# A change to a kernel

A Trainium2 kernel in Tile for eight cores. Each change is traced through the code before it is run; then its result is given, and at the end why.

## The inputs

From the reference program:

~~~python
D_MODEL = 1024
BATCH = 1
SEQ = 512
DEPTH = 2
CHUNK = 64
N_META = 16
N_A_LAYERS = DEPTH // 2
N_B_LAYERS = DEPTH - N_A_LAYERS
CONV_W = 3
HEAD_DIM = 64
N_HEADS = D_MODEL // (2 * HEAD_DIM)
ROT_DIM = HEAD_DIM // 4
ROPE_THETA = 500000.0
Q_BLOCK = 128
N_GROUPS = 4
EXPERTS_PER_GROUP = 8
N_EXPERTS = N_GROUPS * EXPERTS_PER_GROUP
TOP_K = 2
D_EXPERT = 512
ROW_BLOCK = 128
EPS = 1e-6
kernel_name = "yoco_shortconv_diffattn_hiermoe"
_drawn_inputs = setup_float32
def setup_float32(seed: int = 0) -> dict:
    key = jax.random.key(0)
    ks = jax.random.split(key, 24)
    d, f, e = D_MODEL, D_EXPERT, N_EXPERTS
    nrm = lambda k, shp, s: jax.random.normal(k, shp, jnp.float32) * s
    gain = lambda k, shp: 1.0 + 0.02 * jax.random.normal(k, shp, jnp.float32)
    return {
        "x": jax.random.normal(ks[0], (BATCH, SEQ, d), jnp.float32),
        "meta_tokens": nrm(ks[1], (N_META, d), 1.0),
        "a_norm": gain(ks[2], (N_A_LAYERS, d)),
        "a_w_in": nrm(ks[3], (N_A_LAYERS, d, 3 * d), d ** -0.5),
        "a_conv": nrm(ks[4], (N_A_LAYERS, CONV_W, d), CONV_W ** -0.5),
        "a_w_out": nrm(ks[5], (N_A_LAYERS, d, d), d ** -0.5),
        "kv_norm": gain(ks[6], (d,)),
        "w_kv": nrm(ks[7], (d, 2 * d), d ** -0.5),
        "b_norm": gain(ks[8], (N_B_LAYERS, d)),
        "b_w_q": nrm(ks[9], (N_B_LAYERS, d, d), d ** -0.5),
        "b_lambda": nrm(ks[10], (N_B_LAYERS, 4, HEAD_DIM), 0.1),
        "b_subln": gain(ks[11], (N_B_LAYERS, 2 * HEAD_DIM)),
        "b_w_out": nrm(ks[12], (N_B_LAYERS, d, d), d ** -0.5),
        "ffn_norm": gain(ks[13], (DEPTH, d)),
        "r_group": nrm(ks[14], (DEPTH, d, N_GROUPS), d ** -0.5),
        "r_group_b": nrm(ks[15], (DEPTH, N_GROUPS), 0.01),
        "r_expert": nrm(ks[16], (DEPTH, d, e), d ** -0.5),
        "r_expert_b": nrm(ks[17], (DEPTH, e), 0.01),
        "e_gate": nrm(ks[18], (DEPTH, e, d, f), d ** -0.5),
        "e_up": nrm(ks[19], (DEPTH, e, d, f), d ** -0.5),
        "e_down": nrm(ks[20], (DEPTH, e, f, d), f ** -0.5),
        "final_norm": gain(ks[21], (d,)),
    }
def setup_float32(seed=0):
    import zlib
    import numpy as np
    out = dict(_drawn_inputs(seed))
    spreads = {}
    factors = {'b_norm': 3.684,
     'b_subln': 4.117,
     'r_group_b': 8.0,
     'r_expert_b': 3.019,
     'final_norm': 2.749}
    for name, (base, spread) in spreads.items():
        noise = np.random.default_rng([zlib.crc32(name.encode()), seed]).standard_normal(out[name].shape)
        drawn = base * np.exp(spread * noise) if base else spread * noise
        out[name] = __import__('jax').numpy.asarray(drawn.astype(out[name].dtype))
    for name, factor in factors.items():
        out[name] = (out[name] * factor).astype(out[name].dtype)
    return out
def setup_inputs():
    return {k: jnp.asarray(v).astype(jnp.bfloat16) for k, v in setup_float32(0).items()}
~~~

## The kernel

This version passes the check below. Parts that the changes do not touch are left out, as marked.

~~~python
import math
import numpy as np
from concourse import mybir
import concourse.bass as bass
C8 = ("core_a", "core_b", "hbm")
BF = mybir.dt.bfloat16
I32 = mybir.dt.int32
F32 = mybir.dt.float32
FR = mybir.dt.float32r
ACT = mybir.ActivationFunctionType
ALU = mybir.AluOpType
AX = mybir.AxisListType
G8 = [list(range(8))]
ENG = mybir.EngineType
EPS = 1e-6
LAM_INIT = 0.8 - 0.6 * math.exp(-0.3)
D = 1024
CAP = 64
CAPW = 64
CAPSH = 6
NPASS = (528 + CAPW - 1) >> CAPSH
def input_shard_spec():
    return {
        "e_gate": (None, C8, None, None),
        "e_up": (None, C8, None, None),
        "e_down": (None, C8, None, None),
        "b_w_q": (None, None, C8),
    }
def _rot_tables():
    inv = 500000.0 ** (-np.arange(8, dtype=np.float64) * 2.0 / 16)
    pos = np.concatenate([16 + np.arange(512), np.arange(16)]).astype(np.float64)
    ang = pos[None, :] * inv[:, None]
    cos, sin = np.zeros((32, 528), np.float32), np.zeros((32, 528), np.float32)
    for d in range(32):
        cos[d], sin[d] = np.cos(ang[d % 8]), np.sin(ang[d % 8])
    return np.ascontiguousarray(np.concatenate([cos, sin], axis=1))
def _small_tables():
    rm = np.zeros((128, 128), np.float32)
    for m in range(2):
        for d in range(8):
            rm[64 * m + d + 8, 64 * m + d] = -1.0
            rm[64 * m + d, 64 * m + d + 8] = 1.0
    ident = np.eye(128, dtype=np.float32)
    tri = np.triu(np.ones((128, 128), np.float32), 1)
    iota = np.broadcast_to(np.arange(1, CAP + 1, dtype=np.float32), (128, CAP))
    import ml_dtypes
    return np.ascontiguousarray(np.concatenate([ident, rm, tri, iota], axis=1)).astype(ml_dtypes.bfloat16)
def kernel(tc, ins, outs):
    with tc.manual_schedule(engines={ENG.PE, ENG.Activation, ENG.DVE, ENG.Pool, ENG.SP}):
        _kernel(tc, ins, outs)
def _kernel(tc, ins, outs):
    nc = tc.nc
    V, S, P, T = nc.vector, nc.scalar, nc.gpsimd, nc.tensor
    pid = nc.sync.partition_id()
    mm = T.matmul
# ... lines 56 to 58 left out
    def sync_dep(inst, other, why):
        tc.add_manual_dep(inst.ins, other.ins.name,
                          mybir.DependencyInfo(mybir.DependencyClass.Sync, mybir.DependencyReason.DATA), reason=why)
    paced = []
    fence_on = []
    def chain(inst, depth=3):
        paced.append(inst)
        if len(paced) > depth:
            sync_dep(inst, paced[-1 - depth], "pace weight loads")
        if fence_on:
            sync_dep(inst, fence_on.pop(), "weights after exchange")
    def fence(inst):
        fence_on.clear()
        fence_on.append(inst)
    import contextlib
    right = contextlib.ExitStack()
    def right_pool(name):
        return right.enter_context(tc.sbuf_pool(name=name, bufs=1, side="right", reuse_waits="tile"))
# ... lines 77 to 79 left out
    with right, cp as cp, wp as wp, st as st:
        class Exchange:
            def __init__(self, outsl, sems):
                self.cm = tc.collective(replica_groups=G8, shared_outs=outsl, sems=sems)
                self.cc = self.cm.__enter__()
                self.n = [0] * sems
                self.acq = [[] for _ in range(sems)]
            def send(self, dst, src, sem, **kw):
                self.n[sem] += self.cc.remote_dma_broadcast_einops(dst, src, remote_sem=self.cc.sems[sem], **kw)
                self.acq[sem].append(dst)
            def wait(self, acq):
                for i, a in enumerate(acq):
                    self.cc.wait_inc(self.cc.sems[i], self.n[i], acquire=a)
                self.cm.__exit__(None, None, None)
        xch = right_pool("xch")
        recv = [xch.tile([128, 8, 4, 66], BF, name=f"recv{i}") for i in range(2)]
        orv = xch.tile([128, 8, 64], BF, name="orv")
        gall = xch.tile([128, 4, 4], F32, name="gall")
        gmeta = xch.tile([16, 4], F32, name="gmeta")
        xg_cm = tc.sbuf_pool(name="xg0", bufs=1, side="right", reuse_waits="tile")
        xg = xg_cm.__enter__()
        xall0 = xg.tile([128, 4, D], BF, name="xall")
        xmeta0 = xg.tile([128, D], BF, name="xmeta")
# ... lines 103 to 105 left out
        ra0 = pa.tile([128, 8, 66], F32, name="ra0")
        ex_r = Exchange([ra0[:]], 1)
        oneb = cp.tile([128, 512], BF, name="oneb")
        V.memset(oneb[:], 1.0)
        onef = pa.tile([128, 128], F32, name="onef")
        V.memset(onef[:], 1.0)
        epst = cp.tile([128, 1], F32, name="epst")
        V.memset(epst[:], EPS)
        def warm(ps, n, cols=512):
            for _ in range(n):
                mm(ps[:, 0:cols], oneb[:, 0:128], oneb[:, 0:cols], start=True, stop=True)
        xt = pa.tile([128, 5, D], BF, name="xt")
        tab = cp.tile([128, 384 + CAP], BF, name="tab")
        va = pa.tile([8, 128], BF, name="va")
        vecs = pa.tile([64, 128], BF, name="vecs")
        win = pa.tile([128, 8, 3, 128], BF, name="win")
        xo = pa.tile([66, D], BF, name="xo")
# ... lines 123 to 126 left out
        S.dma_start(out=tab[:], in_=tab_d[:, :])
        nc.sync.dma_start(out=xo[0:64, :], in_=ins["x"][0, bass.ds(pid * 64, 64), :])
        S.dma_start(out=xt[:, 0:2, :], in_=ins["x"][0, 0:256].rearrange("(q p) d -> p q d", p=128))
        nc.sync.dma_start(out=xo[64:66, :], in_=ins["meta_tokens"][bass.ds(pid * 2, 2), :])
        S.dma_start(out=va[:], in_=ins["a_norm"][0].rearrange("(k p) -> k p", p=128))
        nc.sync.dma_start(out=xt[:, 2:4, :], in_=ins["x"][0, 256:512].rearrange("(q p) d -> p q d", p=128))
        S.dma_start(out=xt[0:16, 4, :], in_=ins["meta_tokens"][:, :])
# ... lines 134 to 139 left out
        P.dma_start(out=vecs[51:52, :], in_=ins["b_subln"][0:1, :])
        wgt = wp.tile([128, 4, 8, 512], BF, name="wg")
        wut = wp.tile([128, 4, 8, 512], BF, name="wu")
        wdt = wp.tile([128, 4, 4, D], BF, name="wd")
        wout = [w[:, 3].rearrange("p a b -> p (a b)").rearrange("p (k d) -> p k d", k=4) for w in (wgt, wut)]
        wov = ins["a_w_out"][0].rearrange("(k p) d -> p k d", p=128)
        wrb = cp.tile([128, 2, 8, 36], BF, name="wrb")
        rb = cp.tile([66, 2, 36], BF, name="rb")
        lamb = cp.tile([128, 4, 64], BF, name="lamb")
        def load_router(l):
            nc.sync.dma_start(out=wrb[:, l, :, 0:4], in_=ins["r_group"][l].rearrange("(k p) g -> p k g", p=128))
            nc.sync.dma_start(out=wrb[:, l, :, 4:36], in_=ins["r_expert"][l].rearrange("(k p) g -> p k g", p=128))
            nc.sync.dma_start(out=rb[:, l, 0:4], in_=ins["r_group_b"][l:l + 1, :].broadcast_to([66, 4]))
            nc.sync.dma_start(out=rb[:, l, 4:36], in_=ins["r_expert_b"][l:l + 1, :].broadcast_to([66, 32]))
        def expert_pieces(l):
# ... lines 155 to 170 left out
            def gen():
                for pr in range(2):
                    for e in (2 * pr, 2 * pr + 1):
                        yield from load(e, "e_gate")
                        yield from load(e, "e_up")
                    for e in (2 * pr, 2 * pr + 1):
                        yield from load(e, "e_down")
                for hh in range(2):
                    for e in (2, 3):
                        t, src = halves[e]
                        c = slice(512 * hh, 512 * hh + 512)
                        yield lambda t=t, src=src, c=c: chain(nc.sync.dma_start(out=t[:, :, c], in_=src[:, :, c]))
            return tiles, gen()
        def issue(g, n):
            for _ in range(n):
                f = next(g, None)
                if f is None:
                    return
                f()
# ... lines 190 to 192 left out
        winr = pa.tile([128, 8, 3, 128], FR, name="winr")
        vec = cp.tile([128, 64], F32, name="vec")
        xoT = pa.tile([128, 8, 66], F32, name="xoT")
        h0 = st.tile([128, 8, 66], F32, name="h0")
        h1 = st.tile([128, 8, 66], F32, name="h1")
        h2 = st.tile([128, 8, 64], F32, name="h2")
        h3 = st.tile([128, 8, 64], F32, name="h3")
        with tc.psum_pool(name="psA", bufs=5, reuse_waits="tile") as tpp, tc.psum_pool(name="psA1", bufs=1, reuse_waits="tile") as spp:
            wps = spp.tile([128, 512], F32, name="wps")
            warm(wps, 12)
            ms = pa.tile([66, 1], F32, name="ms")
            junk = pa.tile([66, D], BF, name="junk")
            diag = pa.tile([66, 66], F32, name="diag")
            rown = pa.tile([128, 66], F32, name="rown")
# ... lines 207 to 209 left out
            pv = spp.tile([128, 512], BF, name="pv")
            T.transpose(pv[:, 0:8], va[:], idb[0:8, 0:8])
            ga = pa.tile([128, 8], F32, name="ga")
            V.tensor_copy(ga[:], pv[:, 0:8])
            V.tensor_scalar(diag[:], idf[0:66, 0:66], ms[:], None, ALU.mult)
            rp = spp.tile([128, 512], F32, name="rp")
# ... lines 216 to 218 left out
            xT = pa.tile([128, 8, 528], FR, name="xT")
            for s in (0, 2, 1):
                P.tensor_copy(winr[:, :, s, :], win[:, :, s, :])
            for k in range(8):
                tp = tpp.tile([128, 528], BF, name="tp")
# ... lines 224 to 236 left out
        zr = pa.tile([128, 8, 2, 66], BF, name="zr")
        zrv = zr[:].rearrange("p r t c -> p r (t c)")
        ex_z = Exchange([zrv], 1)
        with tc.psum_pool(name="psA2", bufs=1, reuse_waits="tile") as ipp:
            ip = {(hf, s): ipp.tile([128, 512], F32, name=f"ip{hf}{s}") for hf in range(2) for s in range(3)}
            def inproj(s, hf, k):
                o, nn = (0, 272) if hf == 0 else (272, 256)
                mm(ip[(hf, s)][:, 0:nn], winr[:, k, s, :], xT[:, k, o:o + nn], start=k == 0, stop=k == 7)
            R = pa.tile([128, 528], F32, name="R")
            R2 = pa.tile([128, 528], F32, name="R2")
# ... lines 247 to 250 left out
            cu = pa.tile([128, 2 + 528], FR, name="cu")
            P.tensor_scalar(cu[:, 0:2], idf[:, 0:2], 0.0, None, ALU.mult)
            zc = pa.tile([128, 8, 2, 66], BF, name="zc")
            bR = pa.tile([128, 528], F32, name="bR")
            z = pa.tile([128, 528], F32, name="z")
            tt = pa.tile([128, 528], F32, name="tt")
            dcw = pa.tile([128, 3, 128], FR, name="dcw")
            def hv(a, hf):
                return a[:, 0:272] if hf == 0 else a[:, 272:528]
            def front(hf):
# ... lines 261 to 264 left out
                if hf == 0:
                    pv = ipp.tile([128, 512], BF, name="pv2")
# ... lines 267 to 305 left out
            rmr = cp.tile([128, 128], FR, name="rmr")
            fence(P.tensor_copy(rmr[:], tab[:, 128:256]))
            issue(eg0, 6)
            for kk in range(2):
                op = ipp.tile([128, 512], BF, name="pv2")
                for k in range(4):
                    T.transpose(op[:, 66 * k:66 * k + 66], xo[:, 128 * (4 * kk + k):128 * (4 * kk + k) + 128], idb[0:66, 0:66])
                S.copy(xoT[:, 4 * kk:4 * kk + 4, :].rearrange("p a b -> p (a b)"), op[:, 0:264])
            warm(ip[(0, 2)], 8)
        g_kv, g_b, g_f0, g_f1, g_fin = [vec[:, 8 * i:8 * i + 8] for i in range(1, 6)]
        trib = tab[:, 256:384]
        iob = tab[:, 384:384 + CAP]
        wr = cp.tile([128, 2, 8, 36], FR, name="wr")
# ... lines 319 to 321 left out
        with tc.psum_pool(name="psB", bufs=1, reuse_waits="tile") as pb:
            for t in range(2):
                mp = pb.tile([128, 512], F32, name=f"mp{t}")
                for dl in range(4):
                    db = 4 * t + dl
                    for r in range(8):
                        for hl in range(2):
                            i = mm(mp[:, 66 * dl:66 * dl + 66], wout[r // 4][:, r % 4, 128 * db:128 * db + 128], zr[:, r, hl, :],
                                   start=(r == 0 and hl == 0), stop=(r == 7 and hl == 1))
                V.tensor_tensor(h0[:, 4 * t:4 * t + 4, :], mp[:, 0:264].rearrange("p (a b) -> p a b", b=66),
# ... lines 332 to 335 left out
        wqb = wa.tile([128, 8, 128], BF, name="wqb")
        wkb = wa.tile([128, 8, 2, 128], BF, name="wkb")
        wo = wa.tile([128, 8, D], BF, name="wo")
        rot = wa.tile([128, 1056], F32, name="rot")
        wqr = wa.tile([128, 8, 128], FR, name="wqr")
        wkr = wa.tile([128, 8, 2, 128], FR, name="wkr")
        def att_loads():
            kvv = ins["w_kv"].rearrange("(k p) (s c) -> p k s c", p=128, s=2)
            chain(nc.sync.dma_start(out=wqb[:], in_=ins["b_w_q"][0].rearrange("(k p) c -> p k c", p=128)))
            for s in range(2):
                chain(nc.sync.dma_start(out=wkb[:, :, s, :], in_=kvv[:, :, s, bass.ds(pid * 128, 128)]))
        def att_loads2():
            load_router(1)
            P.memset(rot[:, 0:528], 1.0)
            P.memset(rot[:, 528:1056], 0.0)
            for m in range(2):
                nc.sync.dma_start(out=rot[64 * m:64 * m + 16, :], in_=rot_d[16 * m:16 * m + 16, :])
            nc.sync.dma_start(out=lamb[:], in_=ins["b_lambda"][:, :, :].rearrange("o a b -> o (a b)").broadcast_to([128, 256]).rearrange("p (a b) -> p a b", a=4))
        gq8 = cp.tile([128, 8], F32, name="gq8")
        gsub = cp.tile([128, 1], F32, name="gsub")
        lpr = cp.tile([128, 2, 64], F32, name="lpr")
        lsum = cp.tile([128, 2], F32, name="lsum")
        lam = cp.tile([128, 1], F32, name="lam")
        def att_prep():
            P.tensor_scalar(gq8[:], g_b, 0.125, None, ALU.mult)
            P.tensor_scalar(gsub[:], vec[:, 51:52], 1.0 - LAM_INIT, None, ALU.mult)
        def att_scale():
            V.tensor_tensor(wkr[:, :, 0, :], wkb[:, :, 0, :], g_kv.unsqueeze(2).broadcast_to([128, 8, 128]), ALU.mult)
            V.tensor_tensor(wqr[:], wqb[:], gq8[:].unsqueeze(2).broadcast_to([128, 8, 128]), ALU.mult)
            for s in range(1, 2):
                V.tensor_tensor(wkr[:, :, s, :], wkb[:, :, s, :], g_kv.unsqueeze(2).broadcast_to([128, 8, 128]), ALU.mult)
        def lam_prep():
            lv = lamb[:].rearrange("p (a b) c -> p a b c", a=2)
            V.tensor_tensor(lpr[:], lv[:, :, 0, :], lv[:, :, 1, :], ALU.mult)
            V.tensor_reduce(lsum[:], lpr[:], AX.X, ALU.add)
            S.activation(lsum[:], lsum[:], ACT.Exp)
            P.tensor_tensor(wr[:, 1], wrb[:, 1], g_f1.unsqueeze(2).broadcast_to([128, 8, 36]), ALU.mult)
            V.tensor_tensor(lam[:], lsum[:, 1:2], lsum[:, 0:1], ALU.subtract)
            V.tensor_scalar(lam[:], lam[:], -LAM_INIT, None, ALU.add)
        def bc_tok(ap, nt, nb=8):
            return ap.unsqueeze(1).broadcast_to([128, nb, nt])
        def bc_g(ap, nt, nb=8):
            return ap.unsqueeze(2).broadcast_to([128, nb, nt])
        def moe(l, hT, nt, g, ew, hout, ex, xall, xmeta, hook_fence, hook_mid, hook_free, hook_next, hook_sum):
            meta = nt == 66
            nq = 5 if meta else 4
            with tc.sbuf_pool(name=f"moe{l}", bufs=1) as mp_:
                pay = mp_.tile([66, D], BF, name="pay")
                mkz = mp_.tile([128, 1], F32, name="mkz")
                gat = mp_.tile([66, 32], F32, name="gat")
                gx = mp_.tile([128, 5, 4], F32, name="gx")
                if meta:
                    P.memset(gx[:, 4, :], 0.0)
                with tc.psum_pool(name=f"psC{l}", bufs=1, reuse_waits="tile") as pc, tc.sbuf_pool(name=f"rt{l}", bufs=1, reuse_waits="tile") as rt:
                    hr = rt.tile([128, 8, nt], FR, name="hr")
                    sq = rt.tile([128, 8, nt], BF, name="sq")
                    hb = rt.tile([128, 8, nt], BF, name="hb")
                    lp = pc.tile([128, 512], F32, name="lp")
                    mp = pc.tile([128, 512], F32, name="mp")
                    tp = pc.tile([128, 1024], BF, name="tpp")
                    wps = pc.tile([128, 512], F32, name="wps")
                    for t in range(2):
                        ks = slice(4 * t, 4 * t + 4)
                        S.activation(sq[:, ks], hT[:, ks, 0:nt], ACT.Square)
                        V.tensor_tensor(hb[:, ks], hT[:, ks, 0:nt], bc_g(g[:, ks], nt, 4), ALU.mult)
                        S.copy(hr[:, ks], hT[:, ks, 0:nt])
# ... lines 402 to 407 left out
                    rs = mp_.tile([66, 1], F32, name="rs")
                    S.activation(rs[0:nt], mp[0:nt, 0:1], ACT.Ln, bias=epst[0:nt], scale=1.0 / D)
                    S.activation(rs[0:nt], rs[0:nt], ACT.Exp, scale=-0.5)
                    sm = mp_.tile([66, 8], F32, name="sm")
                    L = mp_.tile([66, 36], F32, name="L")
# ... lines 413 to 418 left out
                    eg = mp_.tile([66, 4], F32, name="eg")
                    S.activation(eg[0:nt], L[0:nt, 0:4], ACT.Exp, bias=sm[0:nt, 0:1], accum_out=sm[0:nt, 1:2])
                    pen = mp_.tile([66, 4], F32, name="pen")
                    V.tensor_scalar(pen[0:nt], L[0:nt, 0:4], sm[0:nt, 0:1], 0.0, ALU.add, ALU.is_lt)
                    le = mp_.tile([66, 4, 8], F32, name="le")
# ... lines 424 to 426 left out
                    t8 = mp_.tile([66, 8], F32, name="t8")
                    V.max(t8[0:nt], lef)
                    V.tensor_scalar(sm[0:nt, 2:3], t8[0:nt, 0:1], -1.0, None, ALU.mult)
                    ee = mp_.tile([66, 32], F32, name="ee")
                    S.activation(ee[0:nt], lef, ACT.Exp, bias=sm[0:nt, 2:3])
                    es = mp_.tile([66, 32], F32, name="es")
# ... lines 433 to 445 left out
                    hook_fence()
                ex.wait([[xall[:]] + ([xmeta[0:16, :]] if meta else []), [gall[:]] + ([gmeta[:]] if meta else [])])
                rv = [r[:, :, :, 0:nt] if meta else r[:].rearrange("p r k t -> p (r k t)")[:, 0:2048].rearrange("p (r k t) -> p r k t", r=8, k=4) for r in recv]
                rvf = [r.rearrange("p r k t -> p r (k t)") for r in rv]
# ... lines 450 to 453 left out
                mk = mp_.tile([128, 5, 4], BF, name="mk")
                V.tensor_scalar(mk[:, 0:nq], gx[:, 0:nq], 0.0, None, ALU.is_gt)
                Sd = mp_.tile([128, 5, 4, CAP], BF, name="Sd")
                Sg = mp_.tile([128, 5, 4, CAP], BF, name="Sg")
                pos = mp_.tile([128, 5, 4], F32, name="pos")
                cnt = mp_.tile([128, 1], I32, name="cnt")
                cmx = mp_.tile([128, 1], F32, name="cmx")
                xe = mp_.tile([128, 8, 4, CAP], BF, name="xe")
                gT = mp_.tile([128, 2, 528], BF, name="gT")
                ysb = mp_.tile([128, 2, D], BF, name="ysb")
                part = mp_.tile([128, 2, 8, 4, nt], BF, name="part")
                P.memset(part[:], 0.0)
                with tc.psum_pool(name=f"psD{l}", bufs=3, reuse_waits="tile") as pd, tc.psum_pool(name=f"psE{l}", bufs=2, reuse_waits="tile") as pe, tc.psum_pool(name=f"psF{l}", bufs=1, reuse_waits="tile") as pf:
                    pp = pd.tile([128, 512], F32, name="w")
# ... lines 468 to 472 left out
                    cq = pf.tile([128, 512], F32, name="yp0")
# ... lines 474 to 484 left out
                    for db in range(8):
                        xp = pd.tile([128, 512], F32, name="w")
# ... lines 487 to 497 left out
                    def gate_up(e):
                        wg, wu = ew[(e, "e_gate")], ew[(e, "e_up")]
                        gp = pe.tile([128, 2, 4, CAP], F32, name="gp")
                        for j, w in ((0, wg), (1, wu)):
                            for fb in range(4):
                                for k in range(8):
                                    mm(gp[:, j, fb, :], w[:, k, 128 * fb:128 * fb + 128], xe[:, k, e, :], start=k == 0, stop=k == 7)
                        th = mp_.tile([128, 4, CAP], F32, name=f"th{e % 2}")
                        S.activation(th[:], gp[:, 0], ACT.Tanh, scale=0.5)
                        V.scalar_tensor_tensor(th[:], th[:], 1.0, gp[:, 0], ALU.add, ALU.mult)
                        hs[e] = mp_.tile([128, 4, CAP], BF, name=f"hb{e}")
                        V.tensor_tensor(hs[e][:], th[:], gp[:, 1], ALU.mult)
                    def gates_t():
                        for q in range(nq):
                            n = 128 if q < 4 else 16
                            tp = pd.tile([128, 512], BF, name="w")
                            for pr in range(2):
                                T.transpose(tp[:, 128 * pr:128 * pr + 128], Sg[:, q, 2 * pr:2 * pr + 2, :].rearrange("p a b -> p (a b)"), idb)
                            S.activation(gT[:, :, 128 * q:128 * q + n], tp[:, 0:256].rearrange("p (a b) -> p a b", a=2)[:, :, 0:n], ACT.Copy, scale=0.5)
                    yps = {}
                    def down_mm(pr, hh):
                        yp = yps[(pr, hh)] = pf.tile([128, 512], F32, name=f"yp{hh}")
                        for fb in range(4):
                            for ei in range(2):
                                mm(yp[64 * ei:64 * ei + 64, :], hs[2 * pr + ei][:, fb, :],
                                   ew[(2 * pr + ei, "e_down")][:, fb, 512 * hh:512 * hh + 512], start=fb == 0, stop=fb == 3)
                    def down_out(pr, hh):
                        yp, c = yps[(pr, hh)], 512 * hh
                        V.tensor_copy(ysb[:, pr, c:c + 256], yp[:, 0:256])
                        S.copy(ysb[:, pr, c + 256:c + 512], yp[:, 256:512])
                    def combine(hf):
                        for dl in range(4):
                            db = 4 * hf + dl
                            dst = part[:, hf, :, dl, 0:64].rearrange("p s (q t) -> p s q t", q=4)
                            cpn = pd.tile([128, 512], F32, name="w")
# ... lines 533 to 548 left out
                    def overflow():
                        n = nc.values_load(cnt[0:1, 0:1], min_val=0, max_val=4 * NPASS)
                        with tc.If(n > 4):
                            with tc.For_i(4, n) as i:
                                one_expert(i % 4)
                    def one_expert(e):
# ... lines 555 to 561 left out
                        with tc.For_i(0, 8) as db:
                            xp = pd.tile([128, 512], F32, name="w")
# ... lines 564 to 568 left out
                        th = mp_.tile([128, 4, CAP], F32, name="th0")
                        with tc.For_i(0, 4) as fb:
                            gp = pe.tile([128, 2, 4, CAP], F32, name="gp")
# ... lines 572 to 578 left out
                        for hh in range(2):
                            yq = pd.tile([128, 512], F32, name="w")
# ... lines 581 to 584 left out
                        for q in range(nq):
                            n = 128 if q < 4 else 16
                            tp = pd.tile([128, 512], BF, name="w")
                            T.transpose(tp[0:64, 0:128], Go[:, q], idb)
                            V.tensor_scalar(go[:, 128 * q:128 * q + n], tp[0:64, 0:n], 0.5, None, ALU.mult)
                        with tc.For_i(0, 2) as hf:
                            for dl in range(4):
                                cpn = pd.tile([128, 512], F32, name="w")
# ... lines 593 to 597 left out
                                if meta:
                                    cpm = pd.tile([128, 512], F32, name="w")
# ... lines 600 to 604 left out
                    mt = pf.tile([128, 512], F32, name="mt") if meta else None
# ... lines 606 to 608 left out
                    if meta:
# ... lines 610 to 614 left out
                        gate_up(3)
                    else:
                        gate_up(2)
                        gate_up(3)
# ... lines 619 to 622 left out
                    if meta:
                        warm(pd.tile([128, 512], F32, name="w"), 8)
# ... lines 625 to 639 left out
                with tc.psum_pool(name=f"psG{l}", bufs=1, reuse_waits="tile") as pg:
                    wps = pg.tile([128, 512], F32, name="wps")
                    sp = [pg.tile([128, 512], F32, name=f"sp{i}") for i in range(2)]
                    for i in range(2):
                        for r in range(8):
                            if i + r == 1:
                                fence(ins_)
                                hook_sum()
                            ins_ = mm(sp[i][:, 0:4 * nt], idb, rv[i][:, r].rearrange("p k t -> p (k t)"), start=r == 0, stop=r == 7)
                        if i == 0:
                            warm(wps, 4)
                        V.tensor_tensor(hout[:, 4 * i:4 * i + 4, 0:nt], sp[i][:, 0:4 * nt].rearrange("p (k t) -> p k t", t=nt), hT[:, 4 * i:4 * i + 4, 0:nt], ALU.add)
            return nx
        ew1, eg1 = expert_pieces(1)
        def f0():
            issue(eg0, 30)
            att_loads()
        def wo_loads(a=0, b=1):
            if a == 0:
                att_loads2()
            wv = ins["b_w_out"][0].rearrange("(k p) d -> p k d", p=128)
            for i in range(a, b):
                chain(nc.sync.dma_start(out=wo[:, 2 * i:2 * i + 2, :], in_=wv[:, 2 * i:2 * i + 2, :]))
        def free0():
            nonlocal xg_cm
            xg_cm.__exit__(None, None, None)
            xg_cm = tc.sbuf_pool(name="xap", bufs=1, side="right", reuse_waits="tile")
        def next0():
            p = xg_cm.__enter__()
            xa = [p.tile([128, 8, 4, 66], FR, name=f"xa{i}") for i in range(2)]
            return xa, Exchange([x[:] for x in xa], 2)
        xa, ex_a = moe(0, h0, 66, g_f0, ew0, h1, ex_x, xall0, xmeta0, f0, att_prep, free0, next0, wo_loads)
        def f1():
            issue(eg1, 30)
        with tc.sbuf_pool(name="att", bufs=1) as ap:
            xr = ap.tile([128, 8, 66], FR, name="xr")
            sqa = ap.tile([128, 8, 66], BF, name="sqa")
            rs = ap.tile([128, 66], F32, name="rsa")
            mrow = ap.tile([128, 128], BF, name="mrow")
            P.memset(mrow[:], 0.0)
            for m in range(2):
                P.memset(mrow[64 * m:64 * m + 1, 0:64], -1e30)
            with tc.psum_pool(name="psH", bufs=1, reuse_waits="tile") as ph:
                mp = ph.tile([128, 512], F32, name="ams")
                wps = ph.tile([128, 512], F32, name="wps")
                for t in range(2):
                    ks = slice(4 * t, 4 * t + 4)
                    S.activation(sqa[:, ks], h1[:, ks], ACT.Square)
                    for k in range(4 * t, 4 * t + 4):
                        mm(mp[:, 0:66], oneb[:, 0:128], sqa[:, k, :], start=k == 0, stop=k == 7)
                S.activation(rs[:], mp[:, 0:66], ACT.Ln, bias=epst[:], scale=1.0 / D)
                S.activation(rs[:], rs[:], ACT.Exp, scale=-0.5)
# ... lines 692 to 701 left out
            qT = ap.tile([128, 512], BF, name="qT")
            kT = ap.tile([128, 528], BF, name="kT")
            vt = ap.tile([128, 640], BF, name="vt")
            P.memset(vt[:, 528:640], 0.0)
            vn = ap.tile([128, 5, 128], BF, name="vn")
            qs = ap.tile([128, 512], FR, name="qs")
            ks = ap.tile([128, 528], FR, name="ks")
            t1 = ap.tile([128, 528], BF, name="t1")
            t2 = ap.tile([128, 528], BF, name="t2")
            t3 = ap.tile([128, 512], BF, name="t3")
            t4 = ap.tile([128, 512], BF, name="t4")
            ors = ap.tile([128, 512], F32, name="ors")
            with tc.psum_pool(name="psI", bufs=1, reuse_waits="tile") as pi:
                kp = pi.tile([128, 2, 512], F32, name="kp")
                vp = pi.tile([128, 2, 512], F32, name="vp")
                qp = pi.tile([128, 512], F32, name="qp")
                k2 = pi.tile([128, 512], F32, name="k2")
                q2 = pi.tile([128, 512], F32, name="q2")
                tvf = pi.tile([128, 512], F32, name="tv")
                tv = tvf[:, 0:320].bitcast(BF)
                k2m = tvf[:, 400:416]
                def proj_q(k):
                    mm(qp[:].rearrange("p (r t) -> p r t", r=8), wqr[:, k], xa[k // 4][:, :, k % 4, 0:64], start=k == 0, stop=k == 7)
                def proj_kv(ps, w, k):
                    for h in range(2):
                        i = mm(ps[:, h, 0:264].rearrange("p (r t) -> p r t", r=4), w[:, k], xa[k // 4][:, 4 * h:4 * h + 4, k % 4, :], start=k == 0, stop=k == 7)
                    return i
                def tok(ps):
                    return ps[:, :, 0:264].rearrange("p h (r t) -> p h r t", r=4)
                def split(a):
                    return a[:, 0:512].rearrange("p (h r t) -> p h r t", h=2, r=4), a[:, 512:528].rearrange("p (h r t) -> p h r t", h=2, r=4)
                def evac(fn, dst, ps, *more):
                    (d0, d1), t_ = split(dst), tok(ps)
                    fn(d0, t_[:, :, :, 0:64], *[split(m)[0] for m in more])
                    fn(d1, t_[:, :, :, 64:66], *[split(m)[1] for m in more])
# ... lines 737 to 742 left out
                for k in range(4, 8):
                    i = proj_kv(kp, wkr[:, :, 0, :], k)
                    if k == 4:
                        fence(i)
                evac(S.copy, ks, kp)
                evac(lambda o, a, b: V.tensor_tensor(o, a, b, ALU.mult), t1, kp, cosT)
                for k in range(4, 8):
                    proj_q(k)
                S.copy(qs[:], qp[:])
                mm(k2[:], rmr[:], ks[:, 0:512], start=True, stop=True)
                mm(k2m, rmr[:], ks[:, 512:528], start=True, stop=True)
                P.tensor_tensor(t3[:], qs[:].bitcast(F32), cosT[:, 0:512], ALU.mult)
                V.tensor_tensor(t2[:, 0:512], k2[:], sinT[:, 0:512], ALU.mult)
                V.tensor_tensor(t2[:, 512:528], k2m, sinT[:, 512:528], ALU.mult)
                for k in range(4, 6):
                    proj_kv(vp, wkr[:, :, 1, :], k)
                mm(q2[:], rmr[:], qs[:], start=True, stop=True)
                V.tensor_tensor(kT[:], t1[:], t2[:], ALU.add)
                V.tensor_tensor(t4[:], q2[:], sinT[:, 0:512], ALU.mult)
                V.tensor_tensor(qT[:], t3[:], t4[:], ALU.add)
                for k in range(6, 8):
                    proj_kv(vp, wkr[:, :, 1, :], k)
                evac(S.copy, vt, vp)
                issue(eg1, 8)
                wo_loads(1, 4)
                issue(eg1, 2)
                for q in range(5):
                    T.transpose(tv[:, 128 * q:128 * q + 128], vt[:, 128 * q:128 * q + 128], idb)
                S.copy(vn[:].rearrange("p a b -> p (a b)"), tv[:, 0:640])
            xg_cm.__exit__(None, None, None)
            xg_cm = tc.sbuf_pool(name="xg1", bufs=1, side="right", reuse_waits="tile")
            xall1 = xg_cm.__enter__().tile([128, 4, D], BF, name="xall")
            with tc.psum_pool(name="psJ", bufs=2, reuse_waits="tile") as pj, tc.psum_pool(name="psB2", bufs=2, reuse_waits="tile") as pj1, tc.psum_pool(name="psK", bufs=1, reuse_waits="tile") as pk, tc.psum_pool(name="psT", bufs=1, reuse_waits="tile") as pt:
                op = pk.tile([128, 512], F32, name="op")
                es_ = {}
                def scores(j):
                    nk = 128 * (j + 1)
                    n = nk + 16
                    sst = ap.tile([128, 8], F32, name=f"sst{j}")
                    e = [ap.tile([128, n + 112], BF, name=f"e{m}{j}") for m in range(2)]
                    sps = [pj.tile([128, 1024], F32, name="sp") if j % 2 else pj1.tile([128, 512], F32, name="sq") for m in range(2)]
                    for m in range(2):
                        P.memset(e[m][:, n:n + 112], 0.0)
                    rows = [slice(64 * m, 64 * m + 64) for m in range(2)]
                    qq = [qT[r, 128 * j:128 * j + 128] for r in rows]
                    for m, r in enumerate(rows):
                        mm(sps[m][:, 0:nk], qq[m], kT[r, 0:nk], start=True, stop=False)
                    for m, r in enumerate(rows):
                        mm(sps[m][:, nk - 64:nk], mrow[r, :], oneb[r, 0:64], start=False, stop=j == 3)
                    for m, r in enumerate(rows):
                        mm(sps[m][:, nk:nk + 16], qq[m], kT[r, 512:528], start=j == 3, stop=True)
                    for m in range(2):
                        V.tensor_reduce(sst[:, m:m + 1], sps[m][:, 0:n], AX.X, ALU.max, negate=True)
                        S.activation(e[m][:, 0:n], sps[m][:, 0:n], ACT.Exp, bias=sst[:, m:m + 1], accum_out=sst[:, 2 + m:3 + m])
                    es_[j] = (e, sst)
                dgs = {}
                def diags(j):
                    e, sst = es_[j]
                    dg = ap.tile([128, 2, 128], BF, name=f"dg{j % 2}")
                    V.reciprocal(sst[:, 4:6], sst[:, 2:4])
                    V.tensor_tensor(sst[:, 6:7], sst[:, 5:6], lam[:], ALU.mult)
                    V.tensor_scalar(dg[:, 0, :], idb, sst[:, 4:5], None, ALU.mult)
                    V.tensor_scalar(dg[:, 1, :], idb, sst[:, 6:7], None, ALU.mult)
                    dgs[j] = dg
                ats = {}
                def attend_t(j):
                    nk = 128 * (j + 1)
                    e, sst = es_[j]
                    dg = dgs[j]
                    ta = pt.tile([128, 512], F32, name="ta") if j % 2 else pj.tile([128, 1024], F32, name="sp")
                    for kb in range(j + 1):
                        for m in range(2):
                            mm(ta[:, 128 * kb:128 * kb + 128], e[m][:, 128 * kb:128 * kb + 128], dg[:, m, :], start=m == 0, stop=m == 1)
                    tm = ta[:, nk:nk + 128] if j < 3 else op[:, 0:128]
                    for m in range(2):
                        mm(tm, e[m][:, nk:nk + 128], dg[:, m, :], start=m == 0, stop=m == 1)
                    aT = ap.tile([128, nk + 128], BF, name=f"aT{j}")
                    if j < 3:
                        S.copy(aT[:, 0:nk + 128], ta[:, 0:nk + 128])
                    else:
                        V.tensor_copy(aT[:, nk:nk + 128], tm)
                        V.tensor_copy(aT[:, 0:256], ta[:, 0:256])
                        S.copy(aT[:, 256:nk], ta[:, 256:nk])
                    ats[j] = aT
                def attend_v(j):
                    aT = ats[j]
                    oc = op[:, 128 * j:128 * j + 128]
                    for kb in range(j + 1):
                        mm(oc, vn[:, kb, :], aT[:, 128 * kb:128 * kb + 128], start=kb == 0, stop=False)
                    mm(oc, vn[:, 4, :], aT[:, 128 * j + 128:128 * j + 256], start=False, stop=True)
                def subnorm(h):
                    c = slice(256 * h, 256 * h + 256)
                    S.activation(osq[:, c], op[:, c], ACT.Square)
                    om = pj1.tile([128, 512], F32, name="sq")
                    mm(om[:, 0:256], oneb[:, 0:128], osq[:, c], start=True, stop=True)
                    S.activation(ors[:, c], om[:, 0:256], ACT.Ln, bias=epst[:], scale=1.0 / 128)
                    S.activation(ors[:, c], ors[:, c], ACT.Exp, scale=-0.5)
                    V.scalar_tensor_tensor(osd[:].rearrange("p a b -> p (a b)")[:, c], op[:, c], gsub[:], ors[:, c], ALU.mult, ALU.mult)
                osq = ap.tile([128, 512], BF, name="osq")
                osd = ap.tile([128, 8, 64], BF, name="osd")
                scores(3)
                scores(2)
                diags(3)
                scores(1)
                diags(2)
                attend_t(3)
                scores(0)
                attend_v(3)
                diags(1)
                attend_t(2)
                diags(0)
                attend_v(2)
                attend_t(1)
                attend_v(1)
                subnorm(1)
                attend_t(0)
                attend_v(0)
                wps = pj.tile([128, 1024], F32, name="sp")
# ... lines 861 to 864 left out
            ex_o.wait([[orv[:]]])
            ex_x = Exchange([xall1[:], gall[:]], 2)
            with tc.psum_pool(name="psL", bufs=1, reuse_waits="tile") as pl:
                wps = pl.tile([128, 512], F32, name="wps")
                hp = [pl.tile([128, 512], F32, name=f"hp{i}") for i in range(2)]
                for db in range(8):
                    t, dl = db // 4, db % 4
                    for r in range(8):
                        i = mm(hp[t][:, 64 * dl:64 * dl + 64], wo[:, r, 128 * db:128 * db + 128], orv[:, r, :], start=r == 0, stop=r == 7)
                        if db + r == 0:
                            fence(i)
                    if dl == 3:
                        V.tensor_tensor(h2[:, 4 * t:4 * t + 4], hp[t][:, 0:256].rearrange("p (k t) -> p k t", t=64), h1[:, 4 * t:4 * t + 4, 0:64], ALU.add)
            issue(eg1, 3)
        def f1():
            issue(eg1, 30)
        def free1():
            nonlocal xg_cm
            xg_cm.__exit__(None, None, None)
            xg_cm = tc.sbuf_pool(name="finp", bufs=1, side="right", reuse_waits="tile")
        def next1():
            p = xg_cm.__enter__()
            fin = [p.tile([128, 4, 512], BF, name=f"fin{i}") for i in range(2)]
            return fin, Exchange([x[:] for x in fin], 2)
        fin, ex_f = moe(1, h2, 64, g_f1, ew1, h3, ex_x, xall1, None, f1, lambda: None, free1, next1, lambda: None)
        with tc.sbuf_pool(name="fin", bufs=1) as fp, tc.psum_pool(name="psM", bufs=1, reuse_waits="tile") as pm:
            sq = fp.tile([128, 8, 64], BF, name="fsq")
            hg = fp.tile([128, 8, 64], BF, name="fhg")
            mp = pm.tile([128, 512], F32, name="fms")
            tp = pm.tile([128, 1024], BF, name="ftp")
            rs = fp.tile([64, 1], F32, name="frs")
            for t in range(2):
                ks = slice(4 * t, 4 * t + 4)
                hv = h3[:, ks].rearrange("d k (p q) -> d k p q", q=4)
                S.activation(sq[:, ks].rearrange("d k (q p) -> d k p q", q=4), hv, ACT.Square)
                V.tensor_tensor(hg[:, ks].rearrange("d k (q p) -> d k p q", q=4), hv,
                                g_fin[:, ks].unsqueeze(2).unsqueeze(3).broadcast_to([128, 4, 16, 4]), ALU.mult)
                for k in range(4 * t, 4 * t + 4):
                    mm(mp[0:64, 0:1], sq[:, k, :], oneb[:, 0:1], start=k == 0, stop=k == 7)
                for k in range(4 * t, 4 * t + 4):
                    T.transpose(tp[0:64, 128 * k:128 * k + 128], hg[:, k, :], idb)
            S.activation(rs[:], mp[0:64, 0:1], ACT.Ln, bias=epst[0:64], scale=1.0 / D)
            S.activation(rs[:], rs[:], ACT.Exp, scale=-0.5)
            osb = [fp.tile([64, 512], BF, name=f"osb{i}") for i in range(2)]
# ... lines 909 to 914 left out
            for i in range(2):
                (nc.sync if i == 0 else nc.scalar).dma_start(out=ov[:, :, 512 * i:512 * i + 512], in_=fin[i][:])
        xg_cm.__exit__(None, None, None)
        wa_cm.__exit__(None, None, None)
~~~

## The check

Each version is built for the chip and then run in the instruction-level simulator with its race detector on. The run must end, and the outputs must be finite and agree with the reference within bounds. A version can fail by a data race, a semaphore race, a deadlock, NaN or inf, wrong values, a read of memory that it has not written, or a refusal by the build. The simulator fills memory that was never written with NaN and refuses most reads of bytes that still belong to an earlier tile. Tile gives a tile its slot at its first write; tiles of one tag take their slots in the order in which the code first writes them, while other ready work may be reordered; a deadlock over slots is found when the kernel is built. The race detector takes semaphore waits and drains, with what follows from them, as order. Queue order serves between TensorE's matmuls and transposes, except in the row-tile case below; on another engine it does not order a compute instruction's write after an earlier compute instruction's read, whatever the distance. It also counts as data races, when nothing orders them, two engines on one PSUM bank and 32-partition quadrant, reads included; two matmuls from different row tiles of one tiling mode into one bank and quadrant; and two Pool instructions in which different Q7 cores both read or both write the same 16 partitions, the cores being counted from each operand's start partition. A wait on an engine's compute instruction covers its earlier compute instructions. Most reads of SBUF or PSUM bytes last written under another tensor's name are refused, padding included.

## Change 1, to the kernel above

~~~diff
--- before.py
+++ after.py
@@ -344,7 +344,6 @@
             chain(nc.sync.dma_start(out=wqb[:], in_=ins["b_w_q"][0].rearrange("(k p) c -> p k c", p=128)))
             for s in range(2):
                 chain(nc.sync.dma_start(out=wkb[:, :, s, :], in_=kvv[:, :, s, bass.ds(pid * 128, 128)]))
-        def att_loads2():
             load_router(1)
             P.memset(rot[:, 0:528], 1.0)
             P.memset(rot[:, 528:1056], 0.0)
@@ -655,8 +654,6 @@
             issue(eg0, 30)
             att_loads()
         def wo_loads(a=0, b=1):
-            if a == 0:
-                att_loads2()
             wv = ins["b_w_out"][0].rearrange("(k p) d -> p k d", p=128)
             for i in range(a, b):
                 chain(nc.sync.dma_start(out=wo[:, 2 * i:2 * i + 2, :], in_=wv[:, 2 * i:2 * i + 2, :]))
@@ -763,9 +760,8 @@
                 for k in range(6, 8):
                     proj_kv(vp, wkr[:, :, 1, :], k)
                 evac(S.copy, vt, vp)
-                issue(eg1, 8)
                 wo_loads(1, 4)
-                issue(eg1, 2)
+                issue(eg1, 7)
                 for q in range(5):
                     T.transpose(tv[:, 128 * q:128 * q + 128], vt[:, 128 * q:128 * q + 128], idb)
                 S.copy(vn[:].rearrange("p a b -> p (a b)"), tv[:, 0:640])
@@ -780,17 +776,21 @@
                     n = nk + 16
                     sst = ap.tile([128, 8], F32, name=f"sst{j}")
                     e = [ap.tile([128, n + 112], BF, name=f"e{m}{j}") for m in range(2)]
-                    sps = [pj.tile([128, 1024], F32, name="sp") if j % 2 else pj1.tile([128, 512], F32, name="sq") for m in range(2)]
+                    if j == 0:
+                        sps = [op[:, 144 * m:144 * m + 144] for m in range(2)]
+                    else:
+                        sps = [pj.tile([128, 1024], F32, name="sp") if j % 2 else pj1.tile([128, 512], F32, name="sq") for m in range(2)]
                     for m in range(2):
                         P.memset(e[m][:, n:n + 112], 0.0)
                     rows = [slice(64 * m, 64 * m + 64) for m in range(2)]
                     qq = [qT[r, 128 * j:128 * j + 128] for r in rows]
-                    for m, r in enumerate(rows):
-                        mm(sps[m][:, 0:nk], qq[m], kT[r, 0:nk], start=True, stop=False)
-                    for m, r in enumerate(rows):
-                        mm(sps[m][:, nk - 64:nk], mrow[r, :], oneb[r, 0:64], start=False, stop=j == 3)
-                    for m, r in enumerate(rows):
-                        mm(sps[m][:, nk:nk + 16], qq[m], kT[r, 512:528], start=j == 3, stop=True)
+                    for ms_ in ([0], [1]) if j == 0 else ([0, 1],):
+                        for m in ms_:
+                            mm(sps[m][:, 0:nk], qq[m], kT[rows[m], 0:nk], start=True, stop=False)
+                        for m in ms_:
+                            mm(sps[m][:, nk - 64:nk], mrow[rows[m], :], oneb[rows[m], 0:64], start=False, stop=j == 3)
+                        for m in ms_:
+                            mm(sps[m][:, nk:nk + 16], qq[m], kT[rows[m], 512:528], start=j == 3, stop=True)
                     for m in range(2):
                         V.tensor_reduce(sst[:, m:m + 1], sps[m][:, 0:n], AX.X, ALU.max, negate=True)
                         S.activation(e[m][:, 0:n], sps[m][:, 0:n], ACT.Exp, bias=sst[:, m:m + 1], accum_out=sst[:, 2 + m:3 + m])
@@ -798,7 +798,7 @@
                 dgs = {}
                 def diags(j):
                     e, sst = es_[j]
-                    dg = ap.tile([128, 2, 128], BF, name=f"dg{j % 2}")
+                    dg = ap.tile([128, 2, 128], BF, name=f"dg{j % 3}")
                     V.reciprocal(sst[:, 4:6], sst[:, 2:4])
                     V.tensor_tensor(sst[:, 6:7], sst[:, 5:6], lam[:], ALU.mult)
                     V.tensor_scalar(dg[:, 0, :], idb, sst[:, 4:5], None, ALU.mult)
@@ -809,20 +809,19 @@
                     nk = 128 * (j + 1)
                     e, sst = es_[j]
                     dg = dgs[j]
-                    ta = pt.tile([128, 512], F32, name="ta") if j % 2 else pj.tile([128, 1024], F32, name="sp")
+                    ta = pj.tile([128, 1024], F32, name="sp") if j % 2 else pt.tile([128, 512], F32, name="ta")
                     for kb in range(j + 1):
                         for m in range(2):
                             mm(ta[:, 128 * kb:128 * kb + 128], e[m][:, 128 * kb:128 * kb + 128], dg[:, m, :], start=m == 0, stop=m == 1)
-                    tm = ta[:, nk:nk + 128] if j < 3 else op[:, 0:128]
+                    tm = ta[:, nk:nk + 128]
                     for m in range(2):
                         mm(tm, e[m][:, nk:nk + 128], dg[:, m, :], start=m == 0, stop=m == 1)
                     aT = ap.tile([128, nk + 128], BF, name=f"aT{j}")
                     if j < 3:
                         S.copy(aT[:, 0:nk + 128], ta[:, 0:nk + 128])
                     else:
-                        V.tensor_copy(aT[:, nk:nk + 128], tm)
-                        V.tensor_copy(aT[:, 0:256], ta[:, 0:256])
-                        S.copy(aT[:, 256:nk], ta[:, 256:nk])
+                        V.tensor_copy(aT[:, 0:384], ta[:, 0:384])
+                        S.copy(aT[:, 384:640], ta[:, 384:640])
                     ats[j] = aT
                 def attend_v(j):
                     aT = ats[j]
@@ -842,26 +841,28 @@
                 osd = ap.tile([128, 8, 64], BF, name="osd")
                 scores(3)
                 scores(2)
+                scores(0)
                 diags(3)
                 scores(1)
                 diags(2)
                 attend_t(3)
-                scores(0)
+                diags(0)
+                attend_t(2)
+                diags(1)
                 attend_v(3)
-                diags(1)
-                attend_t(2)
-                diags(0)
+                attend_t(1)
                 attend_v(2)
-                attend_t(1)
-                attend_v(1)
                 subnorm(1)
                 attend_t(0)
+                attend_v(1)
                 attend_v(0)
                 wps = pj.tile([128, 1024], F32, name="sp")
                 warm(wps, 1)
                 subnorm(0)
                 warm(wps, 12)
                 ex_o.send(orv[:], osd[:], 0, rearrange="R P S F -> S P R F")
+                fence(P.memset(mrow[:, 0:1], 0.0))
+                issue(eg1, 5)
             ex_o.wait([[orv[:]]])
             ex_x = Exchange([xall1[:], gall[:]], 2)
             with tc.psum_pool(name="psL", bufs=1, reuse_waits="tile") as pl:
@@ -871,11 +872,8 @@
                     t, dl = db // 4, db % 4
                     for r in range(8):
                         i = mm(hp[t][:, 64 * dl:64 * dl + 64], wo[:, r, 128 * db:128 * db + 128], orv[:, r, :], start=r == 0, stop=r == 7)
-                        if db + r == 0:
-                            fence(i)
                     if dl == 3:
                         V.tensor_tensor(h2[:, 4 * t:4 * t + 4], hp[t][:, 0:256].rearrange("p (k t) -> p k t", t=64), h1[:, 4 * t:4 * t + 4, 0:64], ALU.add)
-            issue(eg1, 3)
         def f1():
             issue(eg1, 30)
         def free1():
~~~

### Trace

1. Hunks in order.
- `att_loads2` is folded into `att_loads`. `load_router(1)`, the two `rot` memsets, the `rot_d` DMAs and the `lamb` DMA move earlier. Buffers: `wrb[:, 1]`, `rb[:, 1]`, `rot`, `lamb`.
- `wo_loads` loses its `a == 0` branch.
- After `evac(S.copy, vt, vp)`: `issue(eg1, 8)`, `wo_loads(1, 4)`, `issue(eg1, 2)` become `wo_loads(1, 4)`, `issue(eg1, 7)`.
- `scores(0)` uses `op[:, 0:144]` and `op[:, 144:288]` in place of two `sq` tiles, and its matmuls run m by m.
- `dg` gets three tags in place of two.
- `attend_t`: odd j takes `sp`, even j takes `ta`; the meta block for j=3 goes to `ta[:, 512:640]`; the evacuation is split at 384.
- The call order of scores, diags and attend changes.
- A new `fence(P.memset(mrow[:, 0:1], 0.0))` and `issue(eg1, 5)` follow the send; the `fence(i)` and `issue(eg1, 3)` in psL go.

2. Moved attention loads. `f0` runs as `hook_fence` in `moe(0)` and now calls the whole of `att_loads`. `rot`, `lamb`, `wrb` and `rb` are allocated before `moe(0)`, and the consumers of the moved loads, `lam_prep`, the attention section and `moe(1)`, come later. `rot` is written in full by the memsets (0:528, 528:1056) before the 16-row DMAs, under the same name, and Tile orders the DMA after the memset. The two memsets touch different bytes of the same partitions, and each Q7 core keeps its own 16 partitions. `wo_loads` now issues only the `wo` piece for i=0 at `hook_sum`. Nothing loses a writer.

3. Weight issue counts. Before: 8 + 2 + 3 = 13 pieces ahead of `f1`. After: 7 + 5 = 12. `f1` still issues up to 30, and `issue` returns when `next(g, None)` gives `None`, so the remainder goes out there. `load` is partly left out, so the bytes per piece cannot be stated, but the order of the generator is unchanged. The fence set at `k == 4` is now taken by the first `chain` of `wo_loads(1, 4)`, so it is still consumed.

4. New Pool memset. `mrow[:, 0:1]` was last read by the matmuls `mm(sps[m][:, nk - 64:nk], mrow[rows[m], :], ...)` in all four scores. The write is traced after those reads, so Tile makes Pool wait on TensorE. `mrow` lives in `ap`, still open. The first piece of `issue(eg1, 5)` takes this instruction as a Sync dependency; the memset waits for nothing that follows it. No cycle appears.

5. PSUM total. `sp` is [128, 1024] F32, 4 KiB, two banks, with bufs=2: four banks. `sq` is two, `op` one, `ta` one. The sum is 8 of 8 banks, as before.

6. Slot order of the tags.
- `sp`: scores(3) m=0, m=1; scores(1) m=0, m=1; attend_t(3); attend_t(1); `wps`. Scores(1) needs the reduce and Exp of scores(3), traced earlier. attend_t(3) needs scores(1) m=0 or m=1 to be evacuated, also traced earlier. attend_t(1) follows the evacuation of scores(1) m=1.
- `sq`: scores(2) twice, then `om` of subnorm(1) and subnorm(0).
- `ta`: attend_t(2), then attend_t(0) after the copy `aT2`.
No wait points forward, so the slots hold no deadlock.

7. `dg` tags. diags(3) takes dg0, diags(2) takes dg2, diags(0) takes dg0 again, diags(1) takes dg1. Does diags(0) overwrite values attend_t(3) still needs? The call order is attend_t(3), then diags(0), so the release of the first dg0 waits for its last matmul. attend_t(0) then reads `dgs[0]`.

8. attend_t(3). `nk` = 512, so `tm = ta[:, 512:640]`, starting exactly at the second bank of the 1024-wide tile; each matmul output is 128 columns in one bank. `V.tensor_copy(aT[:, 0:384], ...)` and `S.copy(aT[:, 384:640], ...)` both touch the first bank; Tile serialises two engines on a bank of one tensor. The ACT read spans two adjacent banks of one tile, contiguous. attend_t(2) ends at 512 columns and fills `ta` exactly.

9. scores(0): bits. `op` is one tile of one bank. For j=0, nk=128, n=144. m=0: `start=True` on 0:128, then accumulation on 64:128, then 128:144 with start False. Its columns 128:144 have their bits cleared by the first matmul, so it overwrites. m=1 then starts on 144:272, clearing the bank's bits; m=0's group is already complete and its data remain. m=1's 272:288 overwrites. This is why the loop `for ms_ in ([0], [1])` exists: the values come out right if the six matmuls land in issue order.

10. scores(0): row tiles. `rows = [slice(64 * m, 64 * m + 64) ...]`, so m=0 contracts over partitions 0–63 and m=1 over 64–127. With K=64 these are two row tiles, at 0 and 64, of one tiling mode. Both write all 128 output partitions of the bank of `op`. Does anything put a wait between m=0's last matmul (`op[:, 128:144]`) and m=1's first (`op[:, 144:272]`)? The only instructions between them are none: the `V.tensor_reduce` and `S.activation` come after both m. The operands `qT`, `kT`, `mrow` and `oneb` were written long before, and their waits concern other engines. The column ranges are disjoint, so no byte dependency arises either, and two TensorE instructions in one bank get only queue order from Tile.

11. Is queue order enough? The Trainium skill's PSUM page states that different row tiles may not access the same PSUM bank at the same time, that the ISA does not restrict this, and that such writes raised the collision error in measurement. Its TensorE page describes tiles with different row groups running concurrently with starts about 4 ns apart. Completion in program order therefore does not keep the two streams apart. The check likewise excepts row tiles from queue order. In the earlier version m=0 and m=1 had separate `sq` tiles, hence separate banks, for j=0; scores(1), (2) and (3) still do.

12. Remaining uses of `op`. attend_v(3) writes `op[:, 384:512]` after the DVE and ACT reads of scores(0) in the same tile, ordered by bank tracking. Its K is 128, the full array. subnorm(1) reads 256:512 after attend_v(2) and (3); attend_v(1) and (0) come later and wait on those readers of the bank. Nothing further fails here.

13. Weighing. The values would be correct, the slots resolve, and the moved loads keep their writers. The one fault is in `scores(0)`: matmuls of row tiles 0 and 64 go into all four quadrants of one bank with nothing but the queue between them. It occurs on every schedule, because TensorE order is as written and no wait can fall there. The forecast is a data race reported on `op`.

Verdict before the run: it fails with a data race (chance of passing: 5 in 100).

### Result

The version failed with a data race.

~~~text
concourse.bass_interp.WorkerRaceCondition: Worker process crashed during simulation: 1 (exit code 1), 2 (exit code 1), 3 (exit code 1), 4 (exit code 1), 5 (exit code 1), 6 (exit code 1), 7 (exit code 1), 8 (exit code 1)
Worker 1 raised bass_rust.PsumBankConflict: PSUM bank conflict (core 0): PE WRITE(op_1595) and the earlier PE WRITE(op_1595) both use PSUM bank 6, partitions 0-31, and nothing orders them: the earlier instruction is PE instruction #1514 and engine PE is only synchronized with PE instructions through #1474. PSUM collision: two Tensor Engine matmuls from different row tiles (stationary operands at SBUF partitions 0 and 64, tiling mode 64x128) write the same PSUM bank quadrant (partitions 0-127 and 0-127) without ordering. The PE array runs different row tiles of one tiling mode concurrently; on  [cut]
Prior Instruction I-1639 :  PE Matmult out=[dt.float32@op_1595_set+128:[[512, 128], [1, 16]]] in=[dt.bfloat16@kT_1485_set+512:[[528, 64], [1, 16]], dt.bfloat16@qT_1484_set:[[512, 64], [1, 128]]] start_tensor_calc=False stop_tensor_calc=True tile_size=(64, 128) tile_position=(0, 0) ldweights=False  layer=timed_kernel
Current Instruction I-1640 :  PE Matmult out=[dt.float32@op_1595_set+144:[[512, 128], [1, 128]]] in=[dt.bfloat16@kT_1485_set+33792:[[528, 64], [1, 128]], dt.bfloat16@qT_1484_set+32768:[[512, 64], [1, 128]]] start_tensor_calc=True stop_tensor_calc=False tile_size=(64, 128) tile_position=(64, 0) ldweights=False  layer=timed_kernel
Prior Instruction Traceback:
File "kernel.py", line 50, in kernel
_kernel(tc, ins, outs)
File "kernel.py", line 844, in _kernel
scores(0)
File "kernel.py", line 793, in scores
mm(sps[m][:, nk:nk + 16], qq[m], kT[rows[m], 512:528], start=j == 3, stop=True)
~~~

## Trying a fix

Steps 10 and 11 found this. I-1639 is m=0's last matmul at column 128, I-1640 m=1's first at 144; rows 0 and 64 both write `op_1595`, bank 6. A repair must separate their banks; idle `ta` can hold m=1 without another bank or an extra wait between them.

~~~diff
--- before.py
+++ after.py
@@ -778,5 +778,5 @@
                     e = [ap.tile([128, n + 112], BF, name=f"e{m}{j}") for m in range(2)]
                     if j == 0:
-                        sps = [op[:, 144 * m:144 * m + 144] for m in range(2)]
+                        sps = [op, pt.tile([128, 512], F32, name="ta")]
                     else:
                         sps = [pj.tile([128, 1024], F32, name="sp") if j % 2 else pj1.tile([128, 512], F32, name="sq") for m in range(2)]
~~~

The two row tiles of `scores(0)` now write different banks, and the total stays at eight. The new risk is the single `ta` slot: m=1 takes it first, its reduce and Exp precede `attend_t(2)`, and `attend_t(0)` comes last, so each reuse waits only on earlier work. `attend_v(3)` waits for the readers of `op`. A fault in the moved loads or the new fence could still have been hidden, but none shows in the printed lines. Chance of passing: 88 in 100.

The patched version passed the check.

The pass confirms that separate banks suffice for `scores(0)`, and that the moved loads, new fence and three `dg` tags hold together with it; none of these was tested alone, and the patched version was not run on a chip. The patch cures the fault. Separate banks were not the only repair, as "must" before the run had it: a real wait between the two row tiles would also have ordered them. The patch gives up the packing of both maps into `op`: `attend_t(2)` must now wait for m=1's readers to release `ta`. The loop over `ms_` stays, though no longer needed.

## Why change 1 failed

The deciding rule is in the check's text and on the Trainium skill's PSUM page: queue order does not serve between different row tiles of one tiling mode in one bank and quadrant. Before the change each m of `scores(0)` had its own `sq` tile, hence its own bank. A chip would be harmed by the failing version: that page reports error 1004 at four or more columns per matmul, as measured on trn2.

The trace in hindsight. The forecast was right. Steps 10 and 11 decided it: step 10 names the pair of matmuls, and step 11 denies that queue order keeps them apart. Step 13's "The values would be correct" is too strong: step 9 had tied the values to the six matmuls landing in issue order, and step 11 denies that queue order keeps the two streams apart. Step 3's counts, "8 + 2 + 3 = 13" pieces before and "7 + 5 = 12" after, agree with the printed `issue` calls. It left the bytes per piece open, because the lines of `load` are partly left out. The patched version keeps the moved loads, the `mrow` fence and the three `dg` tags, so its pass bears out the verdicts of steps 2, 4 and 7 for the whole version, though not for each hunk alone.

To carry over. When a change packs the two K=64 halves of a score computation into one PSUM bank, check the start partitions of the stationary operands: different row tiles of one tiling mode that write the same quadrant need separate banks, or a real wait or an explicit drain between them, and issuing one group after the other is neither.
